# A change to a kernel

A Trainium2 kernel in raw Bass. Each change is traced through the code before it is run; then its result is given, and at the end why.

## The inputs

From the reference program:

~~~python
D_MODEL = 1024
BATCH = 1
SEQ = 1024
DEPTH = 1
N_Q_HEADS = 8
N_KV_HEADS = 2
HEAD_DIM = 64
WINDOW = 128
ATTN_BLOCK = WINDOW
ROPE_THETA = 10000.0
MLSTM_HEADS = 4
MLSTM_HEAD_DIM = 128
MLSTM_CHUNK = 64
CONV_WIDTH = 4
D_FF = -(-8 * D_MODEL // (3 * 256)) * 256
NORM_EPS = 1e-6
ATTN_Q_WIDTH = N_Q_HEADS * HEAD_DIM
ATTN_KV_WIDTH = N_KV_HEADS * HEAD_DIM
MLSTM_WIDTH = MLSTM_HEADS * MLSTM_HEAD_DIM
IN_SPLIT_SIZES = (ATTN_Q_WIDTH, ATTN_KV_WIDTH, ATTN_KV_WIDTH,
                  MLSTM_WIDTH, MLSTM_WIDTH, MLSTM_WIDTH, MLSTM_WIDTH,
                  MLSTM_HEADS, MLSTM_HEADS, D_MODEL, D_MODEL)
IN_WIDTH = sum(IN_SPLIT_SIZES)
RET_HEADS = 8
DSA_HEADS = 8
RET_WIDTH = RET_HEADS * HEAD_DIM
DSA_WIDTH = DSA_HEADS * HEAD_DIM
MIX_WIDTH = RET_WIDTH + DSA_WIDTH
IDX_HEADS = 8
IDX_DIM = 64
TOPK_MAX = 256
RET_CHUNK = 128
Q_BLOCK = 128
D_FF_2 = 2816
CONV_WIDTH_2 = 3
EPS = 1e-6
_drawn_inputs = setup_inputs
def setup_inputs(seed=0):
    out = dict(first_inputs(seed))
    for name, value in second_inputs(seed + 1).items():
        if name != "x":
            out[name + "_2"] = value
    return out
def setup_inputs(seed=0):
    import zlib
    import numpy as np
    out = dict(_drawn_inputs(seed))
    spreads = {}
    factors = {'conv_b': 8.0,
     'attn_sinks': 7.722,
     'mix_norm_post_2': 4.027,
     'ffn_norm_pre_2': 3.753,
     'ffn_norm_post_2': 5.511,
     'conv_b_2': 7.57}
    for name, (base, spread) in spreads.items():
        noise = np.random.default_rng([zlib.crc32(name.encode()), seed]).standard_normal(out[name].shape)
        drawn = base * np.exp(spread * noise) if base else spread * noise
        out[name] = __import__('jax').numpy.asarray(drawn.astype(out[name].dtype))
    for name, factor in factors.items():
        out[name] = (out[name] * factor).astype(out[name].dtype)
    return out
~~~

## The kernel

This version passes the check below. Parts that the changes do not touch are left out, as marked.

~~~python
import itertools
import numpy as np
from contextlib import ExitStack
import concourse.bass as bass
from concourse import mybir
F32 = mybir.dt.float32
R32 = mybir.dt.float32r
I32 = mybir.dt.int32
ALU = mybir.AluOpType
ACT = mybir.ActivationFunctionType
AX = mybir.AxisListType
P = 128
# ... lines 13 to 70 left out
    core.cursor = min(core.cursor, at)
# ... lines 72 to 157 left out
        self.core, self.wt, self.acc, self.modc, self.cst, self.col = core, wt, acc, modc, cst, col
# ... lines 159 to 195 left out
def norm_phase(core, x_sb, h, gain, shift, cst, ms, load=None):
# ... lines 197 to 302 left out
def rows_phase(core, h, wv, chunks, cos, sin, cst, late=None):
# ... lines 304 to 471 left out
        self.core, self.nc, self.cst, self.if_rows, self.b_i, self.b_f = core, core.nc, cst, if_rows, b_i, b_f
# ... lines 473 to 545 left out
def window_phase(core, at, h, wv, qT, kT, v, sink, yaT, taps, conv_bias, qkT, soT, gates_of, cst):
# ... lines 547 to 551 left out
    y = lay(at["y"], "conv", [P, 2, SEQ])
# ... lines 553 to 565 left out
    with nc.Block() as block:
# ... lines 567 to 647 left out
        def _(dve):
# ... lines 649 to 682 left out
            def conv(m, taken):
# ... lines 684 to 691 left out
            for s in range(2 * n_qk + 2):
# ... lines 693 to 696 left out
                if s >= 2:
                    conv(s // 2 - 1, (3,) if s % 2 else (1, 2))
# ... lines 699 to 1041 left out
                banks = 2 + 2 * (i % 2)
                dve.wait_ge(sig_done, M + i + 1)
                dve.wait_ge(br_done, i + 1)
                chain.note(nc.vector.tensor_tensor(g[:, :], g[:, :], core.ps[:, banks + 1, :], ALU.mult))
                dve.wait_ge(back[i % 2], 16 * (i // 2 + 1))
                chain(nc.vector.tensor_tensor(out, out, core.ps[:, banks, :], ALU.mult))
                nc.vector.tensor_tensor(out, out, g[:, :], ALU.add).then_inc(merged, 1)
        @block.scalar
        def _(act):
            def sigmoid(s):
                act.wait_ge(mm_done, s + 1)
                if s >= M + 2:
                    act.wait_ge(merged, s - M - 1)
                elif s >= 2:
                    act.wait_ge(spilled[s % 2], 16 * (s // 2))
                nc.scalar.activation(sg[s % 2][:, :], core.ps[:, s % 2, :], ACT.Sigmoid).then_inc(sig_done, 1)
            def weights(n):
                act.wait_ge(w0_ready, n + 1)
                if n:
                    act.wait_ge(sw_ready, n)
                for hd in range(MH):
                    nc.scalar.activation(w1[:, hd], w0[:, hd], ACT.Exp, bias=gcol[:, n, 0, hd:hd + 1]).then_inc(w_ready, 1)
            def keys(n):
                act.wait_ge(k_turned, n + 1)
                if n:
                    act.wait_ge(state_done, n)
                for hd in range(MH):
                    nc.scalar.activation(kw[:, hd], core.ps[:, 4, hd * MD:(hd + 1) * MD], ACT.Copy, scale=gcol[:, n, 3, hd:hd + 1]).then_inc(kw_ready, 1)
            def carried(n):
                act.wait_ge(inter_done, n + 1)
                if n:
                    act.wait_ge(h_ready, n)
                for hd in range(MH):
                    nc.scalar.activation(num[:, hd], head_at(INTER, hd), ACT.Copy, scale=gcol[:, n, 1, hd:hd + 1]).then_inc(inter_out, 1)
            def square(n):
                act.wait_ge(centred, n + 1)
                if n:
                    act.wait_ge(sums, n)
                nc.scalar.activation(sq[:, :, :], hrow(n), ACT.Square).then_inc(squared, 1)
            for st in range(STEPS):
                n = at_step(st, 0, EVERY, TB + 1)
                if n:
                    square(n - 1)
                n = at_step(st, 1, EVERY, TB)
                if n is not None:
                    weights(n)
                    keys(n)
                n = at_step(st, EVERY // 2 + 1, EVERY, TB)
                if n is not None:
                    carried(n)
                s = at_step(st, KD + 3, KD, M)
                if s is not None:
                    sigmoid(s)
                if st == EVERY * TB:
                    act.wait_ge(h_ready, TB)
                    for k in range(KB):
                        nc.scalar.activation(ya(k, slice(0, SEQ)).hi, yaT[:, k, :], ACT.Copy).then_inc(ya_hi, 1)
                if st == EVERY * (TB + 1) + 2:
                    act.wait_ge(y_out, TB)
                    for k in range(KB):
                        nc.scalar.activation(ym(k, slice(0, SEQ)).hi, soT[:, k, :], ACT.Copy).then_inc(ym_hi, 1)
            for s in range(M - 1, 2 * M):
                sigmoid(s)
class Up:
    CONV, UNITS = 2, 2
    def __init__(self, core, at, h, wg, wu, spill, late, next_w, conv=None):
        self.core, self.nc, self.h, self.sources, self.spill, self.late, self.conv = core, core.nc, h, (wg, wu), spill, late, conv
        base, more_at = at
        lay = core.lay
        self.y = lay(base + 96, "gate_up", [P, 2, 2, SEQ])
        self.raw = lay(base + 112, "w_raw", [P, 2, KD, P])
        self.w = Pair(lay(base + 120, "w_hi", [P, 2, KD, P], R32), lay(base + 128, "w_lo", [P, 2, KD, P], R32))
        self.more = Pair(lay(more_at, "w_hi_more", [P, 2, KD, P], R32), lay(more_at + 8, "w_lo_more", [P, 2, KD, P], R32))
        self.next_w, self.next_raw = next_w, lay(base + 16, "next_raw", [P, D])
        self.next = Pair(lay(base + 20, "next_hi", [P, D], R32), lay(base + 24, "next_lo", [P, D], R32))
        self.ring = lay(base, "act_ring", [P, 6, HALF])
        self.sums = [Pair(lay(base + a, f"h_sum_hi{n}", [P, 4, HALF], R32), lay(base + a + 8, f"h_sum_lo{n}", [P, 4, HALF], R32))
                     for n, a in enumerate((0, 32, 48))]
        self.pairs_raw = lay(base + 16, "pairs_raw", [P, 2, KD, 2 * P])
        self.wp = Pair(lay(base + 64, "pair_hi", [P, 7, 4, P], R32), lay(base + 78, "pair_lo", [P, 7, 4, P], R32))
# ... lines 1122 to 1128 stand in the diff
         self.passed) = (core.sem(n) for n in ("mm_done", "read", "base_done", "taps_done", "silu_done", "act_done", "up_own", "up_hi_done",
                                               "split_done", "passed"))
        (self.sum_made, self.sum_hi, self.sum_lo, self.old_left, self.pool_made, self.pool_own) = (core.sem(n) for n in (
            "sum_made", "sum_hi", "sum_lo", "old_left", "pool_made", "pool_own"))
        (self.pair_sum, self.pair_hi, self.pair_lo, self.m_done, self.copied, self.part, self.gate_done, self.conv_base, self.conv_taps, self.pool_pair) = (
            core.sem(n) for n in ("pair_sums", "pair_hi_done", "pair_lo_done", "m_done", "copied", "part", "gate_done", "conv_base", "conv_taps", "pool_pair"))
        self.pair_got, self.spilled = ([core.sem(f"{n}{j}") for j in range(2)] for n in ("pair_got", "act_spilled"))
        self.next_got, self.next_hi_done, self.next_done, self.ring_got, self.placed = (core.sem(n) for n in ("next_got", "next_hi_done", "next_done", "ring_got", "placed"))
        self.rounds = FT // 2 - self.CONV
    def banks(self, j, s):
        return self.core.ps[:, 4 * j + 2 * s:4 * j + 2 * s + 2, :].rearrange("p b n -> p (b n)")
    def first_w(self, n):
        return (self.w if n < 2 else self.more)[:, n % 2]
    def load_first(self, sp, n):
        if n >= 2:
            sp.wait_ge(self.split_done, n + 1)
        sp.dma_start(self.raw[:, n % 2], self.sources[n % 2][:, :, n // 2 * P:(n // 2 + 1) * P]).then_inc(self.w_got[n % 2], 16)
    def split_first(self, pool, n):
        pool.wait_ge(self.w_got[n % 2], 16 * (n // 2 + 1))
        split_tile(self.nc, pool, self.passed, self.hi_done, n + 1, self.raw[:, n % 2], self.first_w(n), self.split_done)
    def next_first(self):
        two = lambda a: a.rearrange("p (c n) -> p c n", c=2)
        return Pair(two(self.next.hi[:, :]), two(self.next.lo[:, :]))
    def in_rounds(self, eng, body):
        with eng.Fori(0, self.rounds - 1) as i:
            body(i, False)
        body(self.rounds - 1, True)
    def moving(self, p, k):
        h = self.h
        return (lambda: self.sums[0][:, k], lambda: h.half(k, 0), lambda: h.half(4 + k, 1), lambda: self.sums[1][:, k], lambda: self.sums[2][:, k],
                lambda: h.half(4 + k, 0), lambda: h.half(k, 1))[p]()
    def block(self, s, row, col):
        return self.pairs_raw[:, s, 4 * col:4 * col + 4, row * P:(row + 1) * P]
    def factors(self, s, p):
        a = lambda row, col: self.block(s, row, col)
        return ((a(0, 0), a(1, 1), ALU.add), (a(1, 0), a(1, 1), ALU.add), (a(0, 0), a(0, 1), ALU.add), (a(1, 0), a(0, 0), ALU.subtract),
                (a(0, 1), a(1, 1), ALU.subtract), (a(1, 1), None, None), (a(0, 0), None, None))[p]
    def out_tile(self, s, row, half):
        return self.y[:, row, s, half * HALF:(half + 1) * HALF]
    def summed(self, n):
        h, k, kind = self.h, n % 4, n // 4
        a, b, op = ((h.half(k, 0), h.half(4 + k, 1), ALU.add), (h.half(k, 0), h.half(k, 1), ALU.add), (h.half(4 + k, 0), h.half(4 + k, 1), ALU.add),
                    (h.half(k, 1), h.half(4 + k, 1), ALU.subtract), (h.half(4 + k, 0), h.half(k, 0), ALU.subtract))[kind]
        return a, b, op, (self.sums[kind][:, k] if kind < 3 else a)
    def sp(self, sp):
        for j in range(2):
            for s, src in enumerate(self.sources):
                sp.wait_ge(self.split_done, 4 + 2 * j + s + 1)
                sp.dma_start(self.raw[:, s], src[:, :, 2 * P + j * P:3 * P + j * P]).then_inc(self.w_got[s], 16)
        def spill(tile_no, done, j):
            sp.wait_ge(self.act_done, done)
            sp.dma_start(self.spill[:, tile_no, :], self.y[:, j, 1:2, :]).then_inc(self.spilled[j], 16)
        def load(i, s):
            cols = bass.ds(i * (2 * P) + 2 * self.CONV * P, 2 * P)
            sp.dma_start(self.pairs_raw[:, s], self.sources[s][:, :, cols]).then_inc(self.pair_got[s], 16)
        for j in range(2):
            spill(slice(j, j + 1), j + 1, j)
        sp.wait_ge(self.mm_done, 6)
        for s in range(2):
            load(0, s)
        for j in range(2):
            spill(slice(2 + j, 3 + j), 2 + j + 1, j)
        def at_end():
            sp.wait_ge(self.pair_lo, 14 * (self.rounds - 1) + 14)
            sp.dma_start(self.next_raw[:, :], self.next_w).then_inc(self.next_got, 16)
            for j in range(2):
                sp.wait_ge(self.spilled[j], 16 * self.CONV)
            sp.wait_ge(self.m_done, 14 * self.rounds + 1)
            for k in range(4):
                sp.dma_start(self.ring[:, k, :], self.spill[:, k, 0:HALF]).then_inc(self.ring_got, 16)
        def one(i, last):
            for s in range(2):
                if not last:
                    sp.wait_ge(self.pair_lo, i * 14 + (7 + 7 * (s + 1)))
                    load(i + 1, s)
            if last:
                at_end()
                return
            for j in range(2):
                spill(bass.ds(i * 2 + (2 * self.CONV + j), 1), i * 2 + (2 * self.CONV + j + 1), j)
        self.in_rounds(sp, one)
        for j in range(2):
            sp.wait_ge(self.spilled[j], 16 * (self.rounds - 1 + self.CONV))
        sp.wait_ge(self.ring_got, 64)
    def low(self, pool, i, s, p):
        at = i * 14 + (7 * s + p + 1)
        pool.wait_ge(self.pair_hi, at)
        a, b, op = self.factors(s, p)
        src = a if op is None else self.tmp[:, (5 * s + p) % 2, :].rearrange("p (k c) -> p k c", c=P)
        self.nc.gpsimd.tensor_tensor(self.wp.lo[:, p], src, self.wp.hi[:, p].bitcast(F32), ALU.subtract).then_inc(self.pair_lo, 1)
    def pool(self, pool):
        nc = self.nc
        for j in range(2):
            for s in range(2):
                pool.wait_ge(self.w_got[s], 48 + 16 * j)
                pool.wait_ge(self.mm_done, 4 + 2 * j + s + 1)
                split_tile(nc, pool, self.passed, self.hi_done, 4 + 2 * j + s + 1, self.raw[:, s], self.w[:, s], self.split_done)
        pool.sem_inc(self.pair_lo, 7)
        chain = Chain(pool, self.pool_own)
        def whole(m, n):
            a, b, op, dest = self.summed(n)
            t = self.pool_sum[:, :]
            if m:
                pool.wait_ge(self.pool_made, m)
            chain(nc.gpsimd.tensor_tensor(t, a.hi.bitcast(F32), b.hi.bitcast(F32), op))
            chain(nc.gpsimd.tensor_tensor(t, t, a.lo.bitcast(F32), ALU.add))
            chain(nc.gpsimd.tensor_tensor(t, t, b.lo.bitcast(F32), op))
            chain(nc.gpsimd.tensor_scalar(dest.hi, t, 1.0, 0.0, ALU.mult, ALU.add))
            nc.gpsimd.tensor_tensor(dest.lo, t, dest.hi.bitcast(F32), ALU.subtract).then_inc(self.pool_made, 1)
        def lows(i, s):
            for p in range(7):
                self.low(pool, i, s, p)
                if self.conv and p in (1, 2):
                    self.pair(pool, nc.gpsimd, i, s, p + 2)
        pool.wait_ge(self.split_done, 10)
        for m in range(4):
            whole(m, 8 + m)
        lows(0, 0)
        pool.wait_ge(self.old_left, 2)
        for m in range(4, 6):
            whole(m, 12 + m)
        def one(i, last):
            lows(i, 1)
            if not last:
                lows(i + 1, 0)
        self.in_rounds(pool, one)
        pool.wait_ge(self.next_got, 16)
        split_tile(nc, pool, self.passed, self.next_hi_done, 1, self.next_raw[:, :], self.next[:, :], self.next_done)
        pool.wait_ge(self.next_done, 1)
    def pe(self, pe, closing):
        nc, core, h = self.nc, self.core, self.h
        def first(n, hf, turned=()):
            for k in range(KD):
                last = multiply(nc, core.ps[:, 2 * n + hf, :], self.first_w(n)[:, k], h.half(k, hf), k == 0, k == KD - 1)
                if k % 2 and k // 2 < len(turned):
                    closing.turn(pe, turned[k // 2])
            return last
        pe.sem_inc(self.mm_done, 2)
        pe.sem_inc(self.m_done, 7)
        pe.wait_ge(closing.lo_made, KD)
        for n in range(3):
            pe.wait_ge(self.split_done, n + 3)
            first(n, 0)
        for n in range(KD, KD + 4):
            closing.turn(pe, n)
        pe.wait_ge(self.split_done, 6)
        first(3, 0, range(KD + 4, 2 * KD))
        for n in range(4):
            if n == 0:
                pe.wait_ge(closing.lo_made, 2 * KD)
            first(n, 1).then_inc(self.mm_done, 1)
        for j in range(2):
            pe.wait_ge(self.read, 2 + j + 1)
            for s in range(2):
                pe.wait_ge(self.split_done, 4 + 2 * j + s + 3)
                final = j and s
                for hf in (1, 0) if final else (0, 1):
                    order = (*range(4, KD), *range(4)) if final and not hf else range(KD)
                    for k in order:
                        last = multiply(nc, core.ps[:, 4 * j + 2 * s + hf, :], self.w[:, s, k], h.half(k, hf), k == order[0], k == order[-1])
                        if final and k == KD - 1:
                            last.then_inc(self.old_left, 1)
                last.then_inc(self.mm_done, 1)
        pe.wait_ge(self.read, 5)
        def one(i, last):
            for s in range(2):
                for p in range(7):
                    pe.wait_ge(self.pair_lo, i * 14 + (7 * s + 7 + p + 1))
                    if p == 0:
                        pe.wait_ge(self.sum_lo, 4)
                        pe.wait_ge(self.copied, i * 6 + (3 * s + 1))
                    else:
                        pe.wait_ge(self.part, i * 16 + (8 * s + (1, 2, 3, 4, 6, 8)[p - 1]))
                    if p == 3:
                        pe.wait_ge(self.sum_lo, 8)
                    if p == 4:
                        pe.wait_ge(self.pool_made, 4)
                        pe.wait_ge(self.read, 6)
                    if p == 5:
                        pe.wait_ge(self.pool_made, 6)
                    if p == 6:
                        pe.wait_ge(self.sum_lo, 12)
                    for k in range(4):
                        if p == 5 and k > 1:
                            pe.wait_ge(self.sum_lo, 11 + k)
                        done = multiply(nc, core.ps[:, p, :], self.wp[:, p, k], self.moving(p, k), k == 0, k == 3)
                    done.then_inc(self.m_done, 1)
        self.in_rounds(pe, one)
    def sum_high(self, act, n):
        a, b, op, dest = self.summed(n)
        m = self.made_by_dve.index(n)
        act.wait_ge(self.sum_made, m + 1)
        t = self.tmp[:, m % 2, :]
        self.nc.scalar.activation(dest.hi, t, ACT.Copy).then_inc(self.sum_hi, 1)
    def high(self, act, i, s, p):
        a, b, op = self.factors(s, p)
# ... lines 1325 to 1328 left out
        else:
            if p < self.by_dve:
                act.wait_ge(self.pair_sum, i * (2 * self.by_dve) + (self.by_dve * s + p + 1))
# ... lines 1332 to 1335 left out
    def act(self, act):
        nc, y = self.nc, self.y
        def old(i, j):
            act.wait_ge(self.read, 2 * i + j + 1)
            if self.conv:
                taps, bias = self.conv
# ... lines 1342 to 1376 left out
        def one(i, last):
            for s in range(2):
# ... lines 1379 to 1401 left out
                for j in range(2):
                    if self.conv or not s:
                        act.wait_ge(self.part, i * 16 + (8 * s + 8 + 7 + j))
                    if self.conv:
                        taps, bias = self.conv
# ... lines 1407 to 1412 left out
                if self.conv and not s:
# ... lines 1414 to 1436 left out
    def pair(self, eng, ops, i, s, p):
# ... lines 1438 to 1441 left out
        ops.tensor_tensor(t, a, b, op).then_inc(self.pair_sum if p < self.by_dve else self.pool_pair, 1)
    def dve(self, dve):
        nc, conv, y = self.nc, self.conv, self.y
        chain = Chain(dve, self.own)
        dve.sem_inc(self.read, 2)
        def old(i, j):
            if conv:
                for s in range(2):
                    dve.wait_ge(self.base_done, i * 4 + (2 * j + s + 1))
                    for back in (1, 2):
                        at = i * 2 + ((2 - back) * 2 * FT + s * FT + j)
                        chain(nc.vector.scalar_tensor_tensor(
                            y[:, j, s, back:SEQ], self.banks(j, s)[:, 0:SEQ - back], conv[0][:, at:at + 1], y[:, j, s, back:SEQ], ALU.mult, ALU.add))
                    dve.sem_inc(self.read if s else self.taps_done, 1)
            dve.wait_ge(self.silu_done, i * 2 + (j + 1))
            if not conv:
# ... lines 1458 to 1460 left out
            up = y[:, j, 1] if conv else self.banks(j, 1)
            nc.vector.tensor_tensor(y[:, j, 1], y[:, j, 0], up, ALU.mult).then_inc(self.act_done, 1)
            if not conv:
# ... lines 1464 to 1473 left out
        for p in range(self.by_dve):
# ... lines 1475 to 1484 left out
        def one(i, last):
            for s in range(2):
                out = lambda row, half: self.out_tile(s, row, half)
                def make(p):
                    if p >= self.by_dve:
# ... lines 1490 to 1520 left out
                for j in range(2):
                    if conv:
                        dve.wait_ge(self.conv_base, i * 4 + (2 * s + j + 1))
                        for back in (1, 2):
                            if back == 2:
                                dve.wait_ge(self.conv_taps, i * 8 + (4 * s + 2 * j + 1))
                            nc.vector.scalar_tensor_tensor(
                                self.z[:, j, back:SEQ], y[:, j, s, 0:SEQ - back],
                                conv[0][:, bass.ds(i * 2 + ((2 - back) * 2 * FT + s * FT + 2 * self.CONV + j), 1)],
                                self.z[:, j, back:SEQ], ALU.mult, ALU.add).then_inc(self.conv_taps, 1)
                    if s:
                        dve.wait_ge(self.gate_done, i * 2 + (j + 1))
                        if conv:
# ... lines 1534 to 1536 left out
                        up = self.z[:, j] if conv else y[:, j, 1]
# ... lines 1538 to 1547 left out
    def __init__(self, core, at, tile, kt, wv, gain, mix, x_dram, out_dram, cst, h=None, h_gain=None, h_shift=None, late_banks=(5, 7, 1, 3), first=None, acts=None):
        self.core, self.nc, self.tile, self.kt, self.wv, self.gain, self.mix = core, core.nc, tile, kt, wv, gain, mix
# ... lines 1550 to 2307 left out
        self.core, self.nc, self.bias, self.tops = core, core.nc, bias, tops
# ... lines 2309 to 2395 left out
        self.core, self.nc, self.cst, self.mixT, self.qT = core, core.nc, cst, mixT, qT
# ... lines 2397 to 2512 left out
        self.core, self.nc, self.q_tiles, self.k_parts, self.av, self.bias, self.attT, self.cst = core, core.nc, q_tiles, k_parts, av, bias, attT, cst
# ... lines 2514 to 3075 left out
        core = Core(nc, dram)
        core.ps = ctx.enter_context(nc.psum_tensor("psum", [P, 8, 512], F32))
# ... lines 3078 to 3120 left out
        window_phase(core, dict(raw=FREE + 98, w=w_tiles, y=FREE + 106, sc=FREE + 114, pr=FREE + 122, pT=FREE + 130, mask=FREE + 32.5), h, w_in,
                     qT, kT, v, sink, yaT, col("conv_w"), col("conv_b"), qkT, soT,
                     lambda: Gates(core, [FREE + a for a in (122, 126, 130, 32.5, 62, 61.25)], if_rows, bif[:, 0:1], bif[:, 1:2], cst,
                                   lane, R, gcol, dec, v_rows[:, :, :, MD:MD + 1]), cst)
# ... lines 3125 to 3127 left out
        recurrent_phase(core, dict(raw=FREE + 98, w=w_tiles, wb_raw=FREE + 32.5, wb=FREE + 52.5, sg=(FREE + 62, FREE + 134.25), work=FREE + 122, sq=FREE + 52.5),
                        h, w_in, tile_of(dram["w_branch_attn"]), tile_of(dram["w_branch_mlstm"]), qkT[:, 0:4, :], qkT[:, 4:8, :], v_rows, R, gcol, dec,
                        yaT, soT, col("mlstm_norm_w"), lambda k, tok: Pair(yaT_hi[k][:, tok], yaT_lo[:, k, tok]),
                        lambda k, tok: Pair(ymT_hi[:, k, tok], ymT_lo[:, k, tok]), mT,
                        nc.dram_tensor("gates_kept", [2 * KD, P, HALF], F32, kind="Internal").ap(), tile_of(dram["w_out"])[:, 0, :], cst)
# ... lines 3133 to 3187 left out
        close_last(core, Closing(core, dict(raw=H, w=H + 8, gain=H + 24, small=H + 28, a=(FREE + 88, FREE + 96), x=(H + 32, H + 48)),
                                 act2, FT, tile_of(dram["w_down_2"]), col("ffn_norm_post_2"),
                                 lay(FREE + 104, "rows_end", [P, TB, D]), stream[2], out, cst, first=up.next_first(), acts=(act_kept, act2)))
# ... lines 3191 to 3240 left out
~~~

## The check

Each version is built for the chip and then run in the instruction-level simulator with its race detector on. The run must end, and the outputs must be finite and agree with the reference within bounds. A version can fail by a data race, a semaphore race, a deadlock, NaN or inf, wrong values, a read of memory that it has not written, or a refusal by the build. The simulator fills memory that was never written with NaN and refuses most reads of bytes that still belong to an earlier tile.

## Change 1, to the kernel above

~~~diff
--- before.py
+++ after.py
@@ -1122,7 +1122,7 @@
         self.tmp = lay(base + 92, "pair_sum", [P, 2, HALF])
         self.z = lay(base + 112, "conv_out", [P, 2, SEQ])
         self.s1, self.pool_sum = lay(base + 120, "kept", [P, HALF]), lay(base + 112, "pool_sum", [P, HALF])
-        self.by_dve = 3 if conv else 5
+        self.by_dve = 5
         self.made_by_dve = [*range(8), *range(12, 16), 18, 19]
         self.w_got = [core.sem("w_got0"), core.sem("w_got1")]
         (self.mm_done, self.read, self.base_done, self.taps_done, self.silu_done, self.act_done, self.own, self.hi_done, self.split_done,
~~~

### Trace

1. The diff has one hunk. In `Up.__init__`, `self.by_dve = 3 if conv else 5` becomes `self.by_dve = 5`. An `Up` without a conv is unchanged. With a conv, these are touched: the ranges of `for p in range(self.by_dve)` and `if p >= self.by_dve` in `dve`; the semaphore chosen in `pair` (`pair_sum` or `pool_pair`); and the wait in `high`. The buffer involved is `self.tmp`, shape [P, 2, HALF], two slots. No address or shape changes.

2. Does any caller pass a conv? The class default is `conv=None`, and the `Up` construction is in left-out lines. The last block has `CONV_WIDTH_2 = 3`, and `dve` carries tap code under `if conv:` (`back in (1, 2)`, after a wait for `base_done` or `conv_base`). `close_last` uses `up.next_first()`. The inputs include `conv_b_2`. So a conv `Up` is evidently part of the kernel, and the old expression distinguished it.

3. Who makes the pair sums in the conv case? `factors` gives p = 0..4 an operation, while p = 5 and 6 are plain blocks. Before the change, the first DVE loop covers p = 0, 1, 2. Pool covers the rest in `lows`: `if self.conv and p in (1, 2): self.pair(pool, nc.gpsimd, i, s, p + 2)`, hence p = 3 and 4. That Pool line depends on `self.conv`, not on `by_dve`, and the diff leaves it alone.

4. After the change, the DVE loop `for p in range(self.by_dve)` runs p = 0..4 for the first trip (i=0, s=0), and the steady loop's guard `p >= self.by_dve` no longer excludes 3 and 4. Pool still makes p = 3 after `low(0,0,1)` and p = 4 after `low(0,0,2)`. Each of these sums is therefore made twice, once per engine.

5. Where do the two copies land? `low` reads `self.tmp[:, (5 * s + p) % 2, :]`. For s=0, p=3 that is slot 1; for p=4, slot 0. For s=1 they are (8)%2 = 0 and (9)%2 = 1. The left-out part of `pair` forms `t`, but a sum must lie where `low` reads it, and `pair` takes no engine-dependent slot. DVE and Pool thus both write slot 1 for p=3.

6. Does anything order the two writes? Slot 1 last held p=1, so its reuse is free once `low` for p=1 has read it (`pair_lo` count 7+2=9). Such a wait would admit both engines at the same point: Pool has just issued that `low`, and DVE is released by its increment. Nothing printed makes DVE wait for `pool_pair`, and Pool's printed lines between `low` and `pair` have no wait on DVE's sum. The exact waits inside `pair` are left out, but one shared body serves both engines. The Trainium skill states that engines run in parallel and synchronize only through semaphores, so the two writes to slot 1 are unordered.

7. What about the reader? `high` for p=3 waits, under `if p < self.by_dve`, for `pair_sum >= 4` at i=0, s=0. DVE sums 0, 1, 2 give 3; either engine's p=3 then gives 4. ACT can go on to read slot 1 while the other engine is still writing it. Pool is about 2x slower than DVE for two-input ops, so the overlap is likely. That is a second unordered pair on the same bytes.

8. Is the semaphore count also off? `pair` now increments `pair_sum` for every p < 5 from both engines: DVE 5 and Pool 2 per (i, s), hence 7. The waits assume `2 * self.by_dve` = 10 per round, while 14 arrive. For i=1, s=0, p=0 the threshold is 11, which is passed before that sum need exist. A wait that either engine's increment can meet is a semaphore race too, and `pool_pair` is no longer incremented at all.

9. Could it hang first? If a left-out wait on `pool_pair` remained outside an `else` of `p < self.by_dve`, it would stick. The printed `high` puts the `pair_sum` wait under the `if`, and surplus increments release rather than block. No hang follows from printed lines.

10. Ranking: the doubled write to `tmp` slot 1 at i=0, s=0, p=3 is met as the second instruction accesses the bytes, before its own increment is posted. The doubled producer of `pair_sum` follows immediately, and wrong values from early waits come in later rounds. The forecast is failure by a data race on `self.tmp` between Vector and Pool, with the semaphore race the nearest alternative.

Verdict before the run: it fails with a data race (chance of passing: 3 in 100).

### Result

The version failed with a data race.

~~~text
RaceCondition: Single-core race (core 0)
WRITE(sb_pair_sum_627_19139) without proper synchronization with prior op WRITE(sb_pair_sum_627_19139) which is DVE instruction #2230, but this WRITE is only synchronized with DVE instructions through #2228.
Prior Instruction I-21048 : DVE TensorTensor wait:S[pair_lo_done_651]>=9 out=[dt.float32@sb_pair_sum_627_19139_set+512:[[1024, 128], [1, 512]]] in=[dt.float32@sb_pairs_raw_624_19136_set+128:[[4096, 128], [256, 4], [1, 128]], dt.float32@sb_pairs_raw_624_19136_set:[[4096, 128], [256, 4], [1, 128]]] op=AluOpType.subtract  update:S[pair_sums_649]++1
Current Instruction I-22243 :  PL TensorTensor wait:S[pair_lo_done_651]>=9 out=[dt.float32@sb_pair_sum_627_19139_set+512:[[1024, 128], [1, 512]]] in=[dt.float32@sb_pairs_raw_624_19136_set+128:[[4096, 128], [256, 4], [1, 128]], dt.float32@sb_pairs_raw_624_19136_set:[[4096, 128], [256, 4], [1, 128]]] op=AluOpType.subtract  update:S[pair_sums_649]++1
~~~

## Trying a fix

Steps 4 to 6 found this: DVE I-21048 and Pool I-22243 both await `pair_lo_done_651` >= 9 and write slot 1 (`+512`). The repair must leave one producer. Keeping `self.by_dve = 5` means removing Pool's `pair` call in `lows`, which also cures step 8's doubled increments.

~~~diff
--- before.py
+++ after.py
@@ -1239,6 +1239,4 @@
             for p in range(7):
                 self.low(pool, i, s, p)
-                if self.conv and p in (1, 2):
-                    self.pair(pool, nc.gpsimd, i, s, p + 2)
         pool.wait_ge(self.split_done, 10)
         for m in range(4):
~~~

DVE alone now makes sums 0 to 4, so `pair_sum` rises by 5 per (i, s) and 10 per round, as `high` counts. The conv-less `Up` already uses this division. Left-out waits on `pool_pair` would hang if they ignore `by_dve`, and the left-out placement of DVE's `make` calls could meet the conv work in a cycle of waits. Both look unlikely, so passing is expected. Chance of passing: 85 in 100.

The patched version passed the check.

The run confirms that, with DVE as the one producer, no race is left that the check reports; neither feared hang over `pool_pair` or the left-out `make` calls appeared. The forecast guessed at those lines. The patch cures the fault, adds no wait, and gives up the Pool's share in the conv case, as the change implies. In the printed lines `pool_pair` is no longer incremented. The patched version was not run on a chip.

## Why change 1 failed

The rule that decides the case is that two writes to the same bytes from different engines need an order between them. The same wait on both orders each after the earlier use of the slot, not one after the other. The rule comes from the code and the message. Before the change, `by_dve` = 3 gave DVE p = 0..2 and left p = 3 and 4 to the Pool, with a semaphore for each engine.

The results on a chip would likely be wrong (not run). The two writes carry equal values, but both increment `pair_sum`. Sums 0, 1, 2 and p = 3 twice give 5, the threshold of `high` for p = 4, so ACT may read slot 0 before its sum exists.

The trace in hindsight. The deciding steps were 3 to 6, and the message confirms them. One claim falls: step 10 says "wrong values from early waits come in later rounds". The counts already allow it in the first round: threshold 5 (s = 0, p = 4) is met by 3 + 2, and threshold 6 (s = 1, p = 0) by 7. Step 8's 7, 10, 14 and 11 hold. Steps 5 and 6 rested on the left-out body of `pair`; the message settles its slot and its wait. Step 2's guess that a conv `Up` exists is settled too. The semaphore fault of step 8 is absent from the patched version, where only DVE increments `pair_sum`.

To carry over. When a constant that divides work between two engines changes, check that the other engine's share still covers exactly the rest, whether it is derived from the constant or, as here, written apart from it, and recount the increments of the semaphore the constant selects.
